# A change to a kernel

A Trainium2 kernel in raw Bass. Each change is traced through the code before it is run; then its result is given, and at the end why.

## The inputs

From the reference program:

~~~python
D_MODEL = 1024
BATCH = 1
SEQ = 256
DEPTH = 1
CHUNK = 64
Q_BLOCK = 128
POOL_WINDOWS = (2, 4, 8, 16)
N_POOL_GROUPS = len(POOL_WINDOWS)
POOL_WIDTH = D_MODEL // 2
POOL_GROUP = POOL_WIDTH // N_POOL_GROUPS
N_HEADS = 4
HEAD_DIM = D_MODEL // 16
V_HEAD_DIM = 2 * HEAD_DIM
QK_WIDTH = N_HEADS * 2 * HEAD_DIM
ATTN_WIDTH = N_HEADS * V_HEAD_DIM
ROT_DIM = HEAD_DIM // 4
ROPE_THETA = 500000.0
N_BRANCHES = 2
IN_WIDTH = POOL_WIDTH + 2 * QK_WIDTH + ATTN_WIDTH + N_BRANCHES * D_MODEL
N_EXPERTS = 32
TOP_K = 4
D_EXPERT = D_MODEL
SWIGLU_LIMIT = 7.0
SWIGLU_ALPHA = 1.702
NORM_EPS = 1e-6
kernel_name = "hybrid_pool_diffattn_moe_block"
_drawn_inputs = setup_inputs
def setup_inputs(seed: int = 0) -> dict:
    key = jax.random.key(seed)
    ks = jax.random.split(key, 26)
    f32 = jnp.float32
    nrm = lambda k, shape, sc: jax.random.normal(k, shape, f32) * sc
    L, D, E, F = DEPTH, D_MODEL, N_EXPERTS, D_EXPERT
    return {
        "x": nrm(ks[0], (BATCH, SEQ, D), 1.0),
        "mix_norm_g": 1.0 + nrm(ks[1], (L, D), 0.05),
        "w_in": nrm(ks[2], (L, D, IN_WIDTH), D ** -0.5),
        "b_branch_gate": nrm(ks[3], (L, N_BRANCHES * D), 0.02),
        "pool_w": nrm(ks[4], (L, N_POOL_GROUPS, POOL_GROUP, POOL_GROUP), POOL_GROUP ** -0.5),
        "pool_scale": 1.0 + nrm(ks[5], (L, POOL_WIDTH), 0.1),
        "pool_up": nrm(ks[6], (L, POOL_WIDTH, D), POOL_WIDTH ** -0.5),
        "q_norm_g": 1.0 + nrm(ks[7], (L, HEAD_DIM), 0.05),
        "k_norm_g": 1.0 + nrm(ks[8], (L, HEAD_DIM), 0.05),
        "lambda_q1": nrm(ks[9], (L, HEAD_DIM), 0.1),
        "lambda_k1": nrm(ks[10], (L, HEAD_DIM), 0.1),
        "lambda_q2": nrm(ks[11], (L, HEAD_DIM), 0.1),
        "lambda_k2": nrm(ks[12], (L, HEAD_DIM), 0.1),
        "subln_g": 1.0 + nrm(ks[13], (L, V_HEAD_DIM), 0.05),
        "attn_up": nrm(ks[14], (L, ATTN_WIDTH, D), ATTN_WIDTH ** -0.5),
        "w_out": nrm(ks[15], (L, D, D), D ** -0.5),
        "ffn_norm_g": 1.0 + nrm(ks[16], (L, D), 0.05),
        "router_w": nrm(ks[17], (L, D, E), D ** -0.5),
        "router_b": nrm(ks[18], (L, E), 0.01),
        "exp_w_gate": nrm(ks[19], (L, E, D, F), D ** -0.5),
        "exp_b_gate": nrm(ks[20], (L, E, F), 0.02),
        "exp_w_up": nrm(ks[21], (L, E, D, F), D ** -0.5),
        "exp_b_up": nrm(ks[22], (L, E, F), 0.02),
        "exp_w_down": nrm(ks[23], (L, E, F, D), F ** -0.5),
        "exp_b_down": nrm(ks[24], (L, E, D), 0.02),
    }
def setup_inputs(seed=0):
    import zlib
    import numpy as np
    out = dict(_drawn_inputs(seed))
    spreads = {}
    factors = {'b_branch_gate': 3.16,
     'lambda_k1': 5.419,
     'exp_b_gate': 7.054,
     'exp_b_up': 8.0,
     'exp_b_down': 6.691}
    for name, (base, spread) in spreads.items():
        noise = np.random.default_rng([zlib.crc32(name.encode()), seed]).standard_normal(out[name].shape)
        drawn = base * np.exp(spread * noise) if base else spread * noise
        out[name] = __import__('jax').numpy.asarray(drawn.astype(out[name].dtype))
    for name, factor in factors.items():
        out[name] = (out[name] * factor).astype(out[name].dtype)
    return out
~~~

## The kernel

This version passes the check below. Parts that the changes do not touch are left out, as marked.

~~~python
from contextlib import ExitStack
import numpy as np
import concourse.bass as bass
from concourse import mybir
ALU = mybir.AluOpType
ACT = mybir.ActivationFunctionType
AX = mybir.AxisListType
F32 = mybir.dt.float32
F32R = mybir.dt.float32r
BF16 = mybir.dt.bfloat16
I32 = mybir.dt.int32
U32 = mybir.dt.uint32
P = 128
D = 1024
S = 256
NT = S // P
NC = D // P
HEADS, HD, VD = 4, 64, 128
QK = HEADS * 2 * HD
POOLW = 512
NG = 4
PAD = 16
CHUNK = 64
ROT = HD // 4
E = 32
TOPK = 4
F = 1024
EPS = 1e-6
LIMIT, ALPHA = 7.0, 1.702
LAM_INIT = 0.8 - 0.6
MASKED = -1e30
HALF = 512
SLOTS = 8
PIECE = NC * HALF
BLOCK = 64
ROUNDS = S // BLOCK
UNROLL = 4
STEPS = E // UNROLL
PIECES_PER_EXPERT = 6
ARENA = 16400
C_IDENT, C_TRI, C_ONES, C_IOTA, C_INV, C_COS, C_SIN, C_WIDTH = 0, 128, 256, 384, 448, 512, 528, 544
R_MIXG, R_BGATE, R_PSCALE, R_SUBLN, R_FFNG, R_ROWS = 0, 8, 24, 28, 29, 37
# ... lines 43 to 56 left out
def build(nc, A, consts, out):
    with ExitStack() as ctx:
        def sb(name, shape, dt=F32):
            return ctx.enter_context(nc.sbuf_tensor(name, shape, dt))
        def sem(name):
            return ctx.enter_context(nc.semaphore(name))
        ps = ctx.enter_context(nc.psum_tensor("ps", [P, 8, HALF], F32))
        with ExitStack() as same_place:
            ring_r = [same_place.enter_context(nc.sbuf_tensor(f"ring_r{k}", [P, PIECE], F32R)) for k in range(SLOTS)]
# ... lines 66 to 68 left out
        con = sb("con", [P, C_WIDTH])
# ... lines 70 to 72 left out
        with nc.sbuf_tensor("arena_r", [P, ARENA], F32R) as arena_r:
            pass
        arena = sb("arena", [P, ARENA])
        ident = con[:, C_IDENT:C_IDENT + P]
# ... lines 77 to 79 left out
        taken = [0]
        def part(n):
            at = taken[0]
            taken[0] += n
            assert taken[0] <= ARENA, taken[0]
            return arena[:, at:at + n]
        places = {}
        hT = part(NC * S).rearrange("p (c s) -> p c s", c=NC)
        places["q"] = taken[0]
        qT = part(HEADS * S).rearrange("p (h s) -> p h s", h=HEADS)
        places["k"] = taken[0]
        kT = part(HEADS * S).rearrange("p (h s) -> p h s", h=HEADS)
        places["gate"] = taken[0]
        gate = part(2 * NC * S).rearrange("p (c s) -> p c s", c=2 * NC)
        vtok = part(NT * 512).rearrange("p (t c) -> p t c", t=NT)
        places["u"] = taken[0]
        uT = part(NG * (S + PAD)).rearrange("p (g s) -> p g s", g=NG)
        places["p"] = taken[0]
        pT = part(NG * S).rearrange("p (g s) -> p g s", g=NG)
        sums = part(2 * (S + PAD)).rearrange("p (b s) -> p b s", b=2)
# ... lines 100 to 104 left out
        def pair(hi, lo, chunks):
            return tuple(arena_r[:, a:a + chunks * S].rearrange("p (c s) -> p c s", c=chunks) for a in (hi, lo))
        o_split = pair(places["q"], places["k"], HEADS)
        y_split = pair(places["u"], places["p"], NG)
        m_split = pair(places["gate"], places["gate"] + NC * S, NC)
        prow = otok_flat[:, 0:P]
        lamv = otok_flat[:, P:P + 4 * HD].rearrange("p (i d) -> p i d", i=4)
        squares = prob.rearrange("p b m s -> p b (m s)")
        junk = gate[:, NC:, :].rearrange("p (t c) s -> p t (c s)", t=NT)
        first_end = taken[0]
        gq = part(HD)
        gk = part(HD)
# ... lines 117 to 119 left out
        h2 = hT.rearrange("p c s -> p (c s)").rearrange("p (t d) -> p t d", t=NT)
        taken[0] = NC * S
        x2T = part(NC * S).rearrange("p (c s) -> p c s", c=NC)
        h_in = part(2 * NC * BLOCK).rearrange("p (b c h s) -> p b c h s", b=2, c=4, h=2)
        h_got = part(HALF)
        g1 = part(HALF)
        sig = part(HALF)
        gs = part(HALF)
        u1 = part(HALF)
        act_out = part(HALF)
        actT = part(NC * BLOCK).rearrange("p (c h s) -> p c h s", c=4, h=2)
        y_e = part(HALF)
        pickT = part(S)
        pick = part(2 * NT * BLOCK).rearrange("p (b t s) -> p b t s", b=2, t=NT)
        pickw = part(2 * NT * 2 * BLOCK).rearrange("p (b t h s) -> p b t h s", b=2, t=NT, h=2)
        this_e = part(2 * 3 * BLOCK).rearrange("p (b k s) -> p b k s", b=2, k=3)
        bias_rows = part(D)
        rank_tab = part(NT * (ROUNDS + 1) * E).rearrange("p (t n) -> p t n", t=NT)
        comb_tab = part(NT * (ROUNDS + 1) * E).rearrange("p (t n) -> p t n", t=NT)
        places["eq4"] = taken[0]
        eq4 = part(NT * TOPK * E).rearrange("p (t k e) -> p t k e", t=NT, k=TOPK)
        eq4w = part(NT * TOPK * E).rearrange("p (t k e) -> p t k e", t=NT, k=TOPK)
        logit = part(NT * E).rearrange("p (t e) -> p t e", t=NT)
        chosen = part(NT * E).rearrange("p (t e) -> p t e", t=NT)
        combf = part(NT * E).rearrange("p (t e) -> p t e", t=NT)
        ranks = part(NT * E).rearrange("p (t e) -> p t e", t=NT)
        junk2 = (actT.rearrange("p c h s -> p (c h s)"),
                 arena[:, places["eq4"]:places["eq4"] + HALF])
        logitT = g1[:, 0:S]
        assert taken[0] <= first_end, (taken[0], first_end)
        top = sb("top", [P, NT, 8])
        topi = sb("topi", [P, NT, 8], U32)
        topf = sb("topf", [P, NT, 8])
        topw = sb("topw", [P, NT, TOPK])
        junk_o = sb("junk_o", [P, VD])
        scrap = sb("scrap", [P, 2])
        mask_q = sb("mask_q", [1, P], BF16)
        mask_k = sb("mask_k", [1, CHUNK], BF16)
        zrow = sb("zrow", [1, HALF], BF16)
        rounds_i = sb("rounds_i", [1, 1], I32)
        ss = small[:, 0:2]
        rstd = small[:, 2:4]
        qss = small[:, 8:40].rearrange("p (i g) -> p i g", i=4)
        qrs = small[:, 40:72].rearrange("p (i g) -> p i g", i=4)
        lam2 = small[:, 136:138]
# ... lines 165 to 176 left out
        ropeb = sb("ropeb", [P, 8, 16])
        params = ([(gq, A["q_norm_g"][0:1, :].broadcast_to([P, HD])), (gk, A["k_norm_g"][0:1, :].broadcast_to([P, HD]))]
                  + [(lamv[:, i, :], A[n][0:1, :].broadcast_to([P, HD]))
                     for i, n in enumerate(("lambda_q1", "lambda_q2", "lambda_k1", "lambda_k2"))]
                  + [(poolw, A["pool_w"][0].rearrange("g c d -> c g d")),
                     (rw, A["router_w"][0].rearrange("(c p) e -> p c e", p=P)),
                     (rb, A["router_b"][0:1, :].broadcast_to([P, E]))])
        rows = [(R_MIXG, A["mix_norm_g"].rearrange("l (c p) -> (l c) p", p=P)),
                (R_BGATE, A["b_branch_gate"].rearrange("l (c p) -> (l c) p", p=P)),
# ... lines 186 to 188 left out
        PARAMS = len(params)
# ... lines 190 to 262 left out
        rounds_ready = sem("rounds_ready")
        pick_ready = sem("pick_ready")
        first_pick = sem("first_pick")
        gathered = sem("gathered")
        h_in_ready = sem("h_in_ready")
        g_ready = sem("g_ready")
        sig_ready = sem("sig_ready")
        act_ready = sem("act_ready")
        pick_T = sem("pick_T")
        pickT_ready = sem("pickT_ready")
        expert_step = sem("expert_step")
        hg_ready = sem("hg_ready")
        h_turned = sem("h_turned")
        act_T = sem("act_T")
        actT_ready = sem("actT_ready")
        y_ready = sem("y_ready")
        rows_zero = sem("rows_zero")
        bias_in = sem("bias_in")
        scattered = sem("scattered")
        out_ready = sem("out_ready")
        block = ctx.enter_context(nc.Block())
        w_in = A["w_in"][0].rearrange("(c p) n -> p c n", p=P)
        w_out = A["w_out"][0].rearrange("(c p) n -> p c n", p=P)
        def whole(w):
            return w.rearrange("(c p) n -> p c n", p=P)
        def cut(w, half):
            return w[:, :, HALF * half:HALF * (half + 1)]
        front = ([w_in[:, :, 512 + 512 * i:1024 + 512 * i] for i in range(3)] + [w_in[:, :, 0:512]]
                 + [w_in[:, :, 2048 + 512 * i:2560 + 512 * i] for i in range(2)]
                 + [whole(A["pool_up"][0])]
                 + [w_in[:, :, 3072 + 512 * i:3584 + 512 * i] for i in range(2)]
                 + [whole(A["attn_up"][0])] + [cut(w_out, 0), cut(w_out, 1)])
        Q_P, K_P, V_P, U_P, GA_P, PUP_P, GB_P, AUP_P, WO_P = 0, 1, 2, 3, 4, 6, 7, 9, 10
        FRONT = len(front)
        LAND, HIS, H_SLOT = 4, 3, 7
        SPLIT = [K_P, V_P, U_P, GA_P, GA_P + 1, PUP_P, GB_P, GB_P + 1, AUP_P, WO_P, WO_P + 1]
        BY_GPSIMD = (GA_P, GA_P + 1, PUP_P, GB_P)
        def hi_slot(n):
            return LAND + SPLIT.index(n) % HIS
        GB1, WO1 = GB_P + 1, WO_P + 1
        ORDER = [GB1 % LAND, H_SLOT, AUP_P % LAND, hi_slot(AUP_P), WO_P % LAND, hi_slot(WO_P), WO1 % LAND, hi_slot(WO1)]
        LEFT_BY = [GB1, GB1, AUP_P, AUP_P, WO_P, WO_P, WO1, WO1]
        assert sorted(ORDER) == list(range(SLOTS))
        BEFORE = [len([n for n in range(FRONT) if n % LAND == k]) for k in ORDER]
        def as_chunks(ap, wide):
            return ap.rearrange("p (c n) -> p c n", c=4 if wide else NC)
        def front_slot(n, wide=False):
            return as_chunks(ring[:, n % LAND, :], wide)
        def split_piece(n):
            return ring_r[hi_slot(n)][:], ring_r[n % LAND][:]
        def split_slot(n, wide=False):
            return tuple(as_chunks(ap, wide) for ap in split_piece(n))
        def slot(n):
            return as_chunks(ring[:, ORDER[n % SLOTS], :], True)
        h_split = tuple(ring_r[H_SLOT][:, NC * S * i:NC * S * (i + 1)].rearrange("p (c s) -> p c s", c=NC)
                        for i in range(2))
        PARTS = 4
        def lo_count(n, q):
            if n in BY_GPSIMD:
                return w_lo_pool, PARTS * BY_GPSIMD.index(n) + q + 1
            return w_lo, PARTS * [k for k in SPLIT if k not in BY_GPSIMD].index(n) + q + 1
        def quarter(ap, q):
            return ap[:, PIECE // PARTS * q:PIECE // PARTS * (q + 1)]
        units = [(t, h) for t in range(NT) for h in range(HEADS)]
        STEPS_ATT = len(units) + 2
        LATE = 3
# ... lines 329 to 333 left out
        def strip_bank(s):
            return ps[:, strip_no[s] % 2, :]
        def strip_wait(eng, s):
            eng.wait_ge(strip_done, strip_no[s] + 1)
        def strip_release(ins, s):
            ins.then_inc(strip_free[strip_no[s] % 2], 1)
        def strip_read(eng, s):
            eng.wait_ge(strip_free[strip_no[s] % 2], strip_no[s] // 2 + 1)
        def front_piece_free(eng, n):
            last = {Q_P: ("qkv", 1), K_P: ("qkv", 3), V_P: ("qkv", 5), U_P: ("u", 3), GA_P: ("gate", 3),
                    GA_P + 1: ("gate", 7), PUP_P: ("pup", NC - 1), GB_P: ("gate", 11), GB_P + 1: ("gate", 15),
                    AUP_P: ("aup", NC - 1)}
            if n in last:
                strip_wait(eng, last[n])
            else:
                eng.wait_ge(wo_done, 2 + n - WO_P + 1)
        @block.sync
        def _(sp):
            for t in range(NT):
                sp.dma_start(xt[:, t, :], A["x"][0, P * t:P * (t + 1), :]).then_inc(x_in[t], 16)
            for r0, src in rows:
                sp.dma_start(prow[r0:r0 + src.shape[0], :], src).then_inc(rows_in, 16)
            for n, src in enumerate(front):
                if n == 1:
                    for dst, par in params:
                        sp.dma_start(dst, par).then_inc(par_in, 16)
                if n >= LAND:
                    front_piece_free(sp, n - LAND)
                sp.dma_start(front_slot(n, wide=src.shape[1] == 4), src).then_inc(slot_in[n % LAND], 16)
                if n == GB_P + 1:
                    sp.wait_ge(qk_T, 4)
                    for t in range(NT):
                        sp.dma_start(xt[:, t, :], A["x"][0, P * t:P * (t + 1), :]).then_inc(x_again, 16)
            def expert_pieces(step, at, first=False):
                for j in range(UNROLL):
                    for m, name in enumerate(("exp_w_gate", "exp_w_up", "exp_w_down")):
                        w = A[name][0].rearrange("e (h p c) n -> p e h (c n)", h=2, p=P)
                        for half in range(2):
                            n = PIECES_PER_EXPERT * j + 2 * m + half
                            if first and n < SLOTS:
                                front_piece_free(sp, LEFT_BY[n])
                            else:
                                sp.wait_ge(piece_done, at * (UNROLL * PIECES_PER_EXPERT) + (n - SLOTS + 1))
                            src = w[:, bass.ds(step * UNROLL + j, 1), half:half + 1, :]
                            src = src.rearrange("p e h n -> p (e h n)")
                            sp.dma_start(ring[:, ORDER[n % SLOTS], :], src).then_inc(slot_in[ORDER[n % SLOTS]], 16)
            expert_pieces(0, 0, first=True)
            with sp.Fori(1, STEPS) as step:
                expert_pieces(step, step)
            sp.wait_ge(rounds_ready, 1)
            rounds = sp.value_load(rounds_i[0:1, 0:1], min_val=1, max_val=ROUNDS)
            with sp.If(rounds > 1):
                with sp.Fori(1, rounds) as r:
                    with sp.Fori(0, STEPS) as step:
                        expert_pieces(step, r * STEPS + step)
            for t in range(NT):
                for half in range(2):
                    part_cols = slice(HALF * half, HALF * (half + 1))
                    sp.wait_ge(out_ready, 2 * t + half + 1)
                    sp.dma_start(out[0, P * t:P * (t + 1), part_cols], xt[:, t, part_cols]).then_inc(out_done, 16)
            sp.wait_ge(out_done, 16 * 2 * NT)
        @block.tensor
        def _(pe):
            mm, tr = nc.tensor.matmul, nc.tensor.transpose
            ALL = slice(None)
            def piece_wait(n):
                pe.wait_ge(slot_in[n % LAND], 16 * (n // LAND + 1))
            def split_wait(n, q):
                pe.wait_ge(w_hi, PARTS * SPLIT.index(n) + q + 1)
                pe.wait_ge(*lo_count(n, q))
            def mm3(dst, a, b, start, stop):
                mm(dst, a[0], b[1], start=start, stop=False)
                mm(dst, a[1], b[0], start=False, stop=False)
                return mm(dst, a[0], b[0], start=False, stop=stop)
            def both(ops, *at):
                return tuple(ap[at] for ap in ops)
            def strip_start(s):
                n = strip_no[s]
                if n >= 2:
                    pe.wait_ge(strip_free[n % 2], n // 2)
            pe.wait_ge(con_in, 16)
            pe.wait_ge(rows_in, 16 * 5)
            tr(ps[:, 0, 0:R_ROWS], prow[0:R_ROWS, :], ident[0:R_ROWS, 0:R_ROWS]).then_inc(cols_T, 1)
            for t in range(NT):
                pe.wait_ge(h_ready, t + 1)
# ... lines 419 to 451 left out
            def by_channel(s, piece, cc):
                strip_start(s)
                columns = slice(P * cc, P * (cc + 1))
                dst = strip_bank(s)[:, 0:S]
                for c in range(NC):
                    if cc == 0 and c % 2 == 0:
                        split_wait(piece, c // 2)
                    last = mm3(dst, both(split_slot(piece), ALL, c, columns), both(h_split, ALL, c),
                               start=(c == 0), stop=(c == NC - 1))
                last.then_inc(strip_done, 1)
            def u_strip(g):
                by_channel(("u", g), U_P, g)
            def gate_strip(c):
                by_channel(("gate", c), (GA_P if c < NC else GB_P) + (c % NC) // 4, c % 4)
            def group_maps():
                pe.wait_ge(par_in, 16 * PARAMS)
                pe.wait_ge(pooled, NG)
                for i in range(2):
                    s = ("group", i)
                    strip_start(s)
                    for g in range(2):
                        last = mm(strip_bank(s)[:, S * g:S * (g + 1)], poolw[:, 2 * i + g, :], pT[:, 2 * i + g, :],
                                  start=True, stop=True)
                    last.then_inc(strip_done, 1)
# ... lines 476 to 521 left out
            def up(kind, piece, src):
                for m in range(NC):
                    strip_start((kind, m))
                    for k in range(4):
                        if m == 0:
                            split_wait(piece, k)
                        last = mm3(strip_bank((kind, m))[:, 0:S],
                                   both(split_slot(piece, wide=True), ALL, k, slice(P * m, P * (m + 1))),
                                   both(src, ALL, k), start=(k == 0), stop=(k == 3))
                    last.then_inc(strip_done, 1)
# ... lines 532 to 547 left out
            def project(t, half):
                for m in range(NC):
                    if t == 0 and half == 0:
                        pe.wait_ge(m_hi, m + 1)
                        pe.wait_ge(m_lo, m + 1)
                    if t == 0 and m % 2 == 0:
                        split_wait(WO_P + half, m // 2)
                    last = mm3(ps[:, 4 + 2 * t + half, :], both(m_split, ALL, m, slice(P * t, P * (t + 1))),
                               both(split_slot(WO_P + half), ALL, m), start=(m == 0), stop=(m == NC - 1))
                last.then_inc(wo_done, 1)
            def turn_stream(t):
                for q in range(2):
                    pe.wait_ge(x2_ready, 2 * t + q + 1)
                    for c in range(4):
                        last = tr(ps[:, 2 * t + q, P * c:P * (c + 1)],
                                  xt[:, t, P * (4 * q + c):P * (4 * q + c + 1)], ident)
                    last.then_inc(x2_T, 1)
# ... lines 565 to 573 left out
            for k in range(2):
                for c in range(4):
                    last = mm(ps[E * c:E * (c + 1), 4, 0:S], rw[:, 4 * k + c, :], x2T[:, 4 * k + c, :],
                              start=(k == 0), stop=(k == 1))
            last.then_inc(logit_done, 1)
            pe.wait_ge(logitT_ready, 1)
            for t in range(NT):
                last = tr(ps[:, 6 + t, 0:P], logitT[:, P * t:P * (t + 1)], ident)
            last.then_inc(logit_T, 1)
            pe.wait_ge(zero_row, 1)
            for b in range(4):
                mm(ps[:, b, :], zrow[:, 0:P], zrow[:], start=True, stop=True)
            pe.wait_ge(chosen_ready, 1)
            mm(ps[:, 5, 0:E], tri, chosen[:, 0, :], start=True, stop=True)
            mm(ps[:, 5, E:2 * E], ones, chosen[:, 0, :], start=True, stop=False)
            mm(ps[:, 5, E:2 * E], tri, chosen[:, 1, :], start=False, stop=True).then_inc(rank_done, 1)
            for t in range(NT):
                last = mm(ps[0:1, 7, 0:E], ones[:, 0:1], chosen[:, t, :], start=(t == 0), stop=(t == NT - 1))
            last.then_inc(rank_done, 1)
            def gather(buf):
                for t in range(NT):
                    for half in range(2):
                        last = mm(ps[BLOCK * half:BLOCK * (half + 1), 6, :], pick[:, buf, t, :],
                                  h2[:, t, HALF * half:HALF * (half + 1)], start=(t == 0), stop=(t == NT - 1))
                last.then_inc(gathered, 1)
            def turn(bank, src):
                for c in range(4):
                    last = tr(ps[:, bank, P * c:P * (c + 1)], src[:, P * c:P * (c + 1)], ident)
                return last
            def scatter(signal=None):
                for t in range(NT):
                    for half in range(2):
                        rows = slice(BLOCK * half, BLOCK * (half + 1))
                        last = mm(ps[:, 2 * t + half, :], pickT[rows, P * t:P * (t + 1)], y_e[rows, :],
                                  start=False, stop=True, skip_group_check=True)
                        if signal:
                            last.then_inc(signal, 1)
            pe.wait_ge(first_pick, 1)
            pe.wait_ge(h2_ready, 2 * NT)
            gather(0)
            pe.wait_ge(pick_ready, 1)
            pe.wait_ge(hg_ready, 1)
            turn(6, h_got).then_inc(h_turned, 1)
            pe.wait_ge(rows_zero, 1)
            pe.wait_ge(bias_in, 16 * 3)
            pe.wait_ge(rounds_ready, 1)
            rounds = pe.value_load(rounds_i[0:1, 0:1], min_val=1, max_val=ROUNDS)
            with pe.Fori(0, rounds) as r:
                with pe.Fori(0, STEPS) as step:
                    done = (r * STEPS + step) * UNROLL
                    landed = (r * STEPS + step) * (16 * UNROLL * PIECES_PER_EXPERT // SLOTS)
                    for j in range(UNROLL):
                        buf = j % 2
                        def product(k, bank, src):
                            n = PIECES_PER_EXPERT * j + k
                            pe.wait_ge(slot_in[ORDER[n % SLOTS]], landed + 16 * (BEFORE[n % SLOTS] + n // SLOTS + 1))
                            for c in range(4):
                                for half in range(2):
                                    last = mm(ps[BLOCK * half:BLOCK * (half + 1), bank, :], src[:, c, k % 2, :],
                                              slot(n)[:, c, HALF * half:HALF * (half + 1)],
                                              start=False, stop=(k % 2 == 1 and c == 3))
                            last.then_inc(piece_done, 1)
                        def biases(k, bank):
                            for half in range(2):
                                mm(ps[BLOCK * half:BLOCK * (half + 1), bank, :], this_e[:, buf, k, :],
                                   bias_rows[:, HALF * half:HALF * (half + 1)], start=True, stop=False)
                        biases(0, 4)
                        pe.wait_ge(h_in_ready, done + (j + 1))
                        product(0, 4, h_in[:, buf])
                        product(1, 4, h_in[:, buf])
                        pe.wait_ge(y_ready, done + (j + 1))
                        pe.wait_ge(pickT_ready, done + (j + 1))
                        scatter()
                        biases(1, 5)
                        product(2, 5, h_in[:, buf])
                        product(3, 5, h_in[:, buf])
                        pe.wait_ge(pick_ready, done + (j + 2))
                        gather(1 - buf)
                        pe.wait_ge(act_ready, done + (j + 1))
                        turn(7, act_out).then_inc(act_T, 1)
                        for t in range(NT):
                            last = tr(ps[:, 5, P * t:P * (t + 1)], pickw[:, buf, t].rearrange("p h s -> p (h s)"), ident)
                        last.then_inc(pick_T, 1)
                        pe.wait_ge(hg_ready, done + (j + 2))
# ... lines 658 to 661 left out
                        product(5, 7, actT)
            pe.wait_ge(pickT_ready, rounds * E + 1)
            pe.wait_ge(y_ready, rounds * E + 1)
            scatter(signal=scattered)
        @block.scalar
        def _(act):
            fn = nc.scalar.activation
            act.dma_start(con[:], consts).then_inc(con_in, 16)
            act.dma_start(gain[:], A["ffn_norm_g"].rearrange("l (h p c) -> p (l h) c", h=2, p=P)).then_inc(gain_in, 16)
            act.wait_ge(zero_col, 1)
# ... lines 672 to 678 left out
            def hi_part(n, q):
                k = SPLIT.index(n)
                if q == 0:
                    act.wait_ge(slot_in[n % LAND], 16 * (n // LAND + 1))
                    if k >= HIS:
                        front_piece_free(act, SPLIT[k - HIS])
                hi, _lo = split_piece(n)
                nc.scalar.copy(quarter(hi, q), quarter(ring[:, n % LAND, :], q)).then_inc(w_hi, 1)
            def hi_parts(n):
                for q in range(PARTS):
                    hi_part(n, q)
            for t in range(NT):
                for q in range(2):
                    act.wait_ge(hT_ready, 2 * t + q + 1)
                    place = (slice(None), slice(4 * q, 4 * q + 4), slice(P * t, P * (t + 1)))
                    nc.scalar.copy(h_split[0][place], hT[place]).then_inc(h_hi, 1)
            hi_parts(K_P)
            for i in range(4):
# ... lines 697 to 722 left out
            def u_copy(g):
                s = ("u", g)
                strip_wait(act, s)
                strip_release(nc.scalar.copy(uT[:, g, PAD:], strip_bank(s)[:, 0:S]), s)
            def gate_e(c):
                s = ("gate", c)
                strip_wait(act, s)
                strip_release(fn(gate[:, c, :], strip_bank(s)[:, 0:S], ACT.Exp, bias=ngate[:, c:c + 1], scale=-1.0), s)
            def gate_sigmoid(c):
                s = ("gate", c)
                strip_wait(act, s)
                strip_release(fn(gate[:, c, :], strip_bank(s)[:, 0:S], ACT.Sigmoid, bias=bgate[:, c:c + 1]), s)
            def group_hi():
                for i in range(2):
                    s = ("group", i)
                    strip_wait(act, s)
                    if i == 0:
                        act.wait_ge(pooled, NG)
                    for g in range(2):
                        last = fn(y_split[0][:, 2 * i + g, :], strip_bank(s)[:, S * g:S * (g + 1)], ACT.Copy,
                                  scale=cols[:, R_PSCALE + 2 * i + g:R_PSCALE + 2 * i + g + 1])
                    last.then_inc(y_hi, 1)
# ... lines 745 to 750 left out
            for step in range(STEPS_ATT):
                b = step % 2
                if step < len(units):
# ... lines 754 to 756 left out
                    for m in range(2):
                        fn(prob[:, b, m, 0:keys], ps[:, 4 + 2 * b + m, 0:keys], ACT.Exp, bias=mx[:, b, m:m + 1],
                           scale=HD ** -0.5, accum_out=den[:, b, m:m + 1]).then_inc(exp_ready, 1)
                fill[step]()
                if step == STEPS_ATT - 2:
                    group_hi()
                if 1 <= step <= len(units):
                    t, h = units[step - 1]
                    act.wait_ge(diff_T, step)
                    nc.scalar.copy(diffT[:, (step - 1) % 2, 0:P * (t + 1)], ps[:, 2, 0:P * (t + 1)]).then_inc(diffT_ready, 1)
                if step >= 2:
                    t, h = units[step - 2]
                    act.wait_ge(o_done, step - 1)
                    nc.scalar.copy(otok[:, t, VD * h:VD * (h + 1)], ps[:, 3, 0:VD])
                    fn(junk_o[:], ps[:, 3, 0:VD], ACT.Square, accum_out=oss[:, step - 2:step - 1]).then_inc(o_ready, 1)
                for n, q in ahead[step]:
# ... lines 773 to 787 left out
            for m in range(NC):
                act.wait_ge(merged, m + 1)
                nc.scalar.copy(m_split[0][:, m, :], gate[:, NC + m, :]).then_inc(m_hi, 1)
            def squares2(t, half):
                act.wait_ge(x2_ready, 2 * t + half + 1)
                fn(junk2[half], xt[:, t, HALF * half:HALF * (half + 1)], ACT.Square,
                   accum_out=ss2[:, t, half:half + 1]).then_inc(x2_sq, 1)
            def root2(t):
                act.wait_ge(x2_var, t + 1)
                fn(rstd[:, t:t + 1], rstd[:, t:t + 1], ACT.Sqrt).then_inc(x2_std, 1)
            def turned(t):
                act.wait_ge(x2_T, 2 * t + 2)
                nc.scalar.copy(x2T[:, 4:8, P * t:P * (t + 1)],
                               ps[:, 2 * t + 1, :].rearrange("p (c s) -> p c s", c=4)).then_inc(x2T_odd, 1)
            squares2(0, 0)
            for k, name in enumerate(("exp_b_gate", "exp_b_up", "exp_b_down")):
                act.dma_start(bias_rows[E * k:E * (k + 1), :], A[name][0]).then_inc(bias_in, 16)
            squares2(0, 1)
            root2(0)
            squares2(1, 0)
            turned(0)
            turned(1)
            squares2(1, 1)
            root2(1)
            act.wait_ge(logit_done, 1)
            nc.scalar.copy(logitT, ps[:, 4, 0:S]).then_inc(logitT_ready, 1)
            act.wait_ge(top_ready, 1)
            fn(topw[:], topw[:], ACT.Exp).then_inc(top_exp, 1)
            act.wait_ge(gathered, 1)
            nc.scalar.copy(h_got, ps[:, 6, :]).then_inc(hg_ready, 1)
            act.wait_ge(rounds_ready, 1)
            rounds = act.value_load(rounds_i[0:1, 0:1], min_val=1, max_val=ROUNDS)
            with act.Fori(0, rounds) as r:
                with act.Fori(0, STEPS) as step:
                    done = (r * STEPS + step) * UNROLL
                    for j in range(UNROLL):
                        act.wait_ge(g_ready, done + (j + 1))
                        fn(sig, g1, ACT.Sigmoid, scale=ALPHA).then_inc(sig_ready, 1)
                        act.wait_ge(gathered, done + (j + 2))
                        nc.scalar.copy(h_got, ps[:, 6, :]).then_inc(hg_ready, 1)
                        act.wait_ge(act_T, done + (j + 1))
                        nc.scalar.copy(actT.rearrange("p c h s -> p (c h s)"), ps[:, 7, :]).then_inc(actT_ready, 1)
                        act.wait_ge(pick_T, done + (j + 1))
                        nc.scalar.copy(pickT, ps[:, 5, 0:S]).then_inc(pickT_ready, 1)
                        act.wait_ge(piece_done, done * PIECES_PER_EXPERT + (PIECES_PER_EXPERT * j + 6))
                        nc.scalar.copy(y_e, ps[:, 7, :]).then_inc(y_ready, 1)
        @block.gpsimd
        def _(pool):
            steps = [0]
            def own(ins):
                steps[0] += 1
                ins.then_inc(pool_step, 1)
                pool.wait_ge(pool_step, steps[0])
            gp = nc.gpsimd
            own(gp.memset(uT[:, :, 0:PAD], 0.0))
            gp.memset(mask_q[:, 0:CHUNK], 1.0).then_inc(mask_ready, 1)
            gp.memset(mask_q[:, CHUNK:], 0.0).then_inc(mask_ready, 1)
            gp.memset(mask_k[:], MASKED).then_inc(mask_ready, 1)
            pool.wait_ge(mask_ready, 3)
            gp.memset(zrow[:], 0.0).then_inc(zero_row, 1)
            pool.wait_ge(zero_row, 1)
            pool.wait_ge(con_in, 16)
            def lo_parts(n):
                hi, lo = split_piece(n)
                for q in range(PARTS):
                    pool.wait_ge(w_hi, PARTS * SPLIT.index(n) + q + 1)
                    gp.tensor_tensor(quarter(lo, q), quarter(ring[:, n % LAND, :], q), quarter(hi, q).bitcast(F32),
                                     ALU.subtract).then_inc(w_lo_pool, 1)
            lo_parts(BY_GPSIMD[0])
            for g in range(NG):
                if g == NG // 2:
                    lo_parts(BY_GPSIMD[1])
                strip_read(pool, ("u", g))
                cur = uT[:, g, :]
                for k in range(g + 1):
                    lo, shift = (2 << k) - 1, 1 << k
                    nxt = sums[:, k % 2, :]
                    own(gp.tensor_tensor(nxt[:, lo:], cur[:, lo:], cur[:, lo - shift:S + PAD - shift], ALU.add))
                    cur = nxt
                gp.tensor_scalar(pT[:, g, 16:], cur[:, PAD + 16:], 1.0 / (2 << g), None, ALU.mult)
                own(gp.tensor_tensor(pT[:, g, 0:16], cur[:, PAD:PAD + 16], con[:, C_INV + 16 * g:C_INV + 16 * g + 16],
                                     ALU.mult))
                gp.tensor_tensor(pT[:, g, :], pT[:, g, :], uT[:, g, PAD:], ALU.subtract).then_inc(pooled, 1)
            for n in BY_GPSIMD[2:]:
                lo_parts(n)
            for m in range(NC):
                pool.wait_ge(m_hi, m + 1)
                gp.tensor_tensor(m_split[1][:, m, :], gate[:, NC + m, :], m_split[0][:, m, :].bitcast(F32),
                                 ALU.subtract).then_inc(m_lo, 1)
            pool.wait_ge(wo_done, 1)
            gp.memset(y_e, 0.0).then_inc(y_ready, 1)
            pool.wait_ge(y_ready, 1)
            gp.memset(pickT, 0.0).then_inc(pickT_ready, 1)
            pool.wait_ge(pickT_ready, 1)
            gp.memset(bias_rows[3 * E:, :], 0.0).then_inc(rows_zero, 1)
        @block.vector
        def _(dve):
            v = nc.vector
            steps = [0]
            def own(ins):
                steps[0] += 1
                ins.then_inc(dve_step, 1)
                dve.wait_ge(dve_step, steps[0])
            def wide(col, shape, axis):
                return col.unsqueeze(axis).broadcast_to(shape)
            v.memset(scrap[:, 0:1], 1.0).then_inc(zero_col, 1)
            for t in range(NT):
                dve.wait_ge(x_sq, t + 1)
                v.tensor_scalar(rstd[:, t:t + 1], ss[:, t:t + 1], 1.0 / D, EPS, ALU.mult, ALU.add).then_inc(x_var, 1)
            for t in range(NT):
                dve.wait_ge(x_std, t + 1)
# ... lines 899 to 912 left out
            def minus(dst, whole_ap, hi):
                return v.tensor_tensor(dst, whole_ap, hi.bitcast(F32), ALU.subtract)
            def lo_part(n, q):
                dve.wait_ge(w_hi, PARTS * SPLIT.index(n) + q + 1)
                hi, lo = split_piece(n)
                minus(quarter(lo, q), quarter(ring[:, n % LAND, :], q), quarter(hi, q)).then_inc(w_lo, 1)
            def lo_parts(n):
                for q in range(PARTS):
                    lo_part(n, q)
            for t in range(NT):
                for q in range(2):
                    dve.wait_ge(h_hi, 2 * t + q + 1)
                    place = (slice(None), slice(4 * q, 4 * q + 4), slice(P * t, P * (t + 1)))
                    minus(h_split[1][place], hT[place], h_split[0][place]).then_inc(h_lo, 1)
            lo_parts(K_P)
            dve.wait_ge(par_in, 16 * PARAMS)
            own(v.tensor_tensor(lamv[:, 0:2, :], lamv[:, 0:2, :], lamv[:, 2:4, :], ALU.mult))
            v.tensor_reduce(lam2, lamv[:, 0:2, :], AX.X, ALU.add).then_inc(lam_sum, 1)
            for i in range(4):
                w, t = divmod(i, NT)
# ... lines 933 to 935 left out
                own(v.tensor_reduce(qss[:, i, :], squares[:, i % 2, :].rearrange("p (g d) -> p g d", d=HD), AX.X, ALU.add))
                v.tensor_scalar(qrs[:, i, :], qss[:, i, :], 1.0 / HD, EPS, ALU.mult, ALU.add).then_inc(qk_var, 1)
                dve.wait_ge(qk_std, i + 1)
                own(v.reciprocal(qrs[:, i, :], qrs[:, i, :]))
# ... lines 940 to 948 left out
                own(v.tensor_tensor(z[:, :, 0:8], z[:, :, 0:8], ropeb[:, :, 0:8], ALU.subtract))
                v.tensor_tensor(z[:, :, 8:16], z[:, :, 8:16], ropeb[:, :, 8:16], ALU.add).then_inc(qk_ready, 1)
            lo_parts(U_P)
            for t in range(NT):
# ... lines 953 to 958 left out
            def sigmoid_rest(c):
                strip_read(dve, ("gate", c))
                own(v.tensor_scalar(gate[:, c, :], gate[:, c, :], 1.0, None, ALU.add))
                return v.reciprocal(gate[:, c, :], gate[:, c, :])
            for step in range(len(units)):
# ... lines 964 to 974 left out
                v.scalar_tensor_tensor(out=diff[:, b, 0:keys], in0=prob[:, b, 0, 0:keys], scalar=den[:, b, 0:1],
                                       in1=prob[:, b, 1, 0:keys], op0=ALU.mult, op1=ALU.add).then_inc(diff_ready, 1)
            for i in range(2):
                s = ("group", i)
# ... lines 979 to 985 left out
            dve.wait_ge(o_ready, len(units))
            v.tensor_scalar(ors, oss, 1.0 / VD, EPS, ALU.mult, ALU.add).then_inc(o_var, 1)
            def head_norms():
                dve.wait_ge(o_std, 1)
                own(v.reciprocal(ors, ors))
                for t in range(NT):
                    z = otok[:, t, :].rearrange("p (h d) -> p h d", h=HEADS)
                    v.tensor_tensor(z, z, wide(ors[:, HEADS * t:HEADS * (t + 1)], [P, HEADS, VD], 2),
                                    ALU.mult).then_inc(o_normed, 1)
# ... lines 995 to 1004 left out
            for t in range(NT):
                dve.wait_ge(o_hi, t + 1)
                part_t = (slice(None), slice(None), slice(P * t, P * (t + 1)))
                v.scalar_tensor_tensor(out=o_split[1][part_t], in0=ps[:, 2 + t, :].rearrange("p (h s) -> p h s", h=HEADS),
                                       scalar=subln8, in1=o_split[0][part_t].bitcast(F32), op0=ALU.mult,
                                       op1=ALU.subtract).then_inc(o_lo, 1)
            lo_parts(WO_P)
            for m in range(NC):
# ... lines 1013 to 1016 left out
                strip_read(dve, s)
                v.tensor_tensor(gate[:, NC + m, :], gate[:, m, :], gate[:, NC + m, :], ALU.add).then_inc(merged, 1)
            lo_parts(WO_P + 1)
            dve.wait_ge(x_again, 16 * NT)
            def residual(t, half):
                dve.wait_ge(wo_done, 2 * t + half + 1)
                z = xt[:, t, HALF * half:HALF * (half + 1)]
                v.tensor_tensor(z, z, ps[:, 4 + 2 * t + half, :], ALU.add).then_inc(x2_ready, 1)
            def normed(t):
                dve.wait_ge(x2_sq, 2 * t + 2)
                own(v.tensor_tensor(ss[:, t:t + 1], ss2[:, t, 0:1], ss2[:, t, 1:2], ALU.add))
                v.tensor_scalar(rstd[:, t:t + 1], ss[:, t:t + 1], 1.0 / D, EPS, ALU.mult, ALU.add).then_inc(x2_var, 1)
                dve.wait_ge(x2_std, t + 1)
                own(v.reciprocal(rstd[:, t:t + 1], rstd[:, t:t + 1]))
                for half in range(2):
                    part_cols = slice(HALF * half, HALF * (half + 1))
                    v.tensor_scalar(h2[:, t, part_cols].rearrange("q (c p) -> q p c", c=4),
                                    xt[:, t, part_cols].rearrange("q (p c) -> q p c", c=4), rstd[:, t:t + 1], None,
                                    ALU.mult).then_inc(h2_ready, 1)
            def turned(t):
                dve.wait_ge(x2_T, 2 * t + 1)
                v.tensor_copy(x2T[:, 0:4, P * t:P * (t + 1)],
                              ps[:, 2 * t, :].rearrange("p (c s) -> p c s", c=4)).then_inc(x2T_even, 1)
            residual(0, 0)
            residual(0, 1)
            normed(0)
            v.tensor_tensor(rw, rw, wide(cols[:, R_FFNG:R_FFNG + NC], [P, NC, E], 2), ALU.mult).then_inc(rw_ready, 1)
            residual(1, 0)
            turned(0)
            residual(1, 1)
            turned(1)
            normed(1)
            dve.wait_ge(logit_T, 1)
            own(v.tensor_reduce(logit, ps[:, 6:8, 0:P].rearrange("p t (g e) -> p t e g", g=4), AX.X, ALU.add))
            for t in range(NT):
                last = v.scalar_tensor_tensor(out=logit[:, t, :], in0=logit[:, t, :], scalar=rstd[:, t:t + 1], in1=rb,
                                              op0=ALU.mult, op1=ALU.add)
            own(last)
            for t in range(NT):
                last = v.max(top[:, t, :], logit[:, t, :])
            own(last)
            v.tensor_tensor(topw[:], top[:, :, 0:TOPK], top[:, :, 0:1].broadcast_to([P, NT, TOPK]),
                            ALU.subtract).then_inc(top_ready, 1)
            for t in range(NT):
                last = v.max_index(topi[:, t, :], top[:, t, :], logit[:, t, :])
# ... lines 1062 to 1066 left out
            own(last)
            v.tensor_reduce(chosen, eq4.rearrange("p t k e -> p t e k"), AX.X, ALU.add).then_inc(chosen_ready, 1)
            dve.wait_ge(top_exp, 1)
            own(v.tensor_reduce(psum4, topw[:], AX.X, ALU.add))
            own(v.reciprocal(psum4, psum4))
            own(v.tensor_tensor(topw[:], topw[:], wide(psum4, [P, NT, TOPK], 2), ALU.mult))
            dve.wait_ge(rank_done, 1)
            own(v.tensor_tensor(ranks, ps[:, 5, 0:2 * E].rearrange("p (t e) -> p t e", t=NT), chosen, ALU.mult))
            def rank_block(r):
                return v.tensor_scalar(rank_tab[:, :, E * r:E * (r + 1)], ranks, -1.0 - BLOCK * r, None, ALU.add)
            own(rank_block(0))
            def select(n, buf):
                for t in range(NT):
                    last = v.tensor_scalar(pick[:, buf, t, :], iota, rank_tab[:, t, bass.ds(n, 1)], None, ALU.is_equal)
                return last
            def weigh(n, buf):
                for t in range(NT):
                    v.tensor_scalar(pickw[:, buf, t], wide(iota, [P, 2, BLOCK], 1), rank_tab[:, t, bass.ds(n, 1)],
                                    comb_tab[:, t, bass.ds(n, 1)], ALU.is_equal, ALU.mult)
            def name_expert(e, buf):
                for k in range(3):
                    last = v.tensor_copy(this_e[:, buf, k, :],
                                         con[:, bass.ds(e + (C_IDENT + E * k), 1)].broadcast_to([P, BLOCK]))
                last.then_inc(pick_ready, 1)
            select(0, 0).then_inc(first_pick, 1)
            name_expert(0, 0)
            for r in range(1, ROUNDS + 1):
                last = rank_block(r)
            own(last)
            dve.wait_ge(rank_done, 2)
            own(v.tensor_reduce(cnt, ps[0:1, 7, 0:E], AX.X, ALU.max))
            own(v.tensor_scalar(cnt2[:, 0:1], cnt, float(BLOCK), 1.0, ALU.is_gt, ALU.add))
            own(v.scalar_tensor_tensor(out=cnt2[:, 1:2], in0=cnt, scalar=2.0 * BLOCK, in1=cnt2[:, 0:1],
                                       op0=ALU.is_gt, op1=ALU.add))
            v.scalar_tensor_tensor(out=rounds_i[:], in0=cnt, scalar=3.0 * BLOCK, in1=cnt2[:, 1:2],
                                   op0=ALU.is_gt, op1=ALU.add).then_inc(rounds_ready, 1)
            for t in range(NT):
                last = v.tensor_tensor(eq4w[:, t], eq4[:, t], wide(topw[:, t, :], [P, TOPK, E], 2), ALU.mult)
            own(last)
            own(v.tensor_reduce(combf, eq4w.rearrange("p t k e -> p t e k"), AX.X, ALU.add))
            own(v.tensor_copy(comb_tab.rearrange("p t (r e) -> p t r e", e=E),
                          combf.unsqueeze(2).broadcast_to([P, NT, ROUNDS + 1, E])))
            weigh(0, 0)
            def gathered_in(buf):
                v.tensor_tensor(h_in[:, buf], ps[:, 6, :].rearrange("p (c h s) -> p c h s", c=4, h=2),
                                wide(gain[:].rearrange("p h c -> p c h"), [P, 4, 2, BLOCK], 3),
                                ALU.mult).then_inc(h_in_ready, 1)
            dve.wait_ge(gain_in, 16)
# ... lines 1115 to 1140 left out
            for t in range(NT):
                for half in range(2):
                    dve.wait_ge(scattered, 2 * t + half + 1)
                    z = xt[:, t, HALF * half:HALF * (half + 1)]
                    v.tensor_tensor(z, z, ps[:, 2 * t + half, :], ALU.add).then_inc(out_ready, 1)
_INS = ["x", "mix_norm_g", "w_in", "b_branch_gate", "pool_w", "pool_scale", "pool_up", "q_norm_g", "k_norm_g",
        "lambda_q1", "lambda_k1", "lambda_q2", "lambda_k2", "subln_g", "attn_up", "w_out", "ffn_norm_g",
        "router_w", "router_b", "exp_w_gate", "exp_b_gate", "exp_w_up", "exp_b_up", "exp_w_down", "exp_b_down"]
def kernel(**inputs):
# ... lines 1150 to 1153 left out
    for name in _INS:
        a = np.ascontiguousarray(inputs[name])
        arrays["in_" + name] = a
        aps[name] = nc.dram_tensor("in_" + name, a.shape, mybir.dt.from_np(a.dtype), kind="ExternalInput").ap()
    arrays["shape_constants"] = shape_constants()
    consts = nc.dram_tensor("shape_constants", (P, C_WIDTH), F32, kind="ExternalInput").ap()
    out = nc.dram_tensor("out", (1, S, D), F32, kind="ExternalOutput").ap()
# ... lines 1161 to 1164 left out
~~~

## The check

Each version is built for the chip and then run in the instruction-level simulator with its race detector on. The run must end, and the outputs must be finite and agree with the reference within bounds. A version can fail by a data race, a semaphore race, a deadlock, NaN or inf, wrong values, a read of memory that it has not written, or a refusal by the build. The simulator fills memory that was never written with NaN and refuses most reads of bytes that still belong to an earlier tile.

## Change 1, to the kernel above

~~~diff
--- before.py
+++ after.py
@@ -132,8 +132,13 @@
         pickT = part(S)
         pick = part(2 * NT * BLOCK).rearrange("p (b t s) -> p b t s", b=2, t=NT)
         pickw = part(2 * NT * 2 * BLOCK).rearrange("p (b t h s) -> p b t h s", b=2, t=NT, h=2)
-        this_e = part(2 * 3 * BLOCK).rearrange("p (b k s) -> p b k s", b=2, k=3)
-        bias_rows = part(D)
+        places["expert"] = taken[0]
+        part(2 * P)
+        this_e = arena_r[:, places["expert"]:places["expert"] + 2 * P].rearrange("p (b h s) -> p b h s", b=2, h=2)
+        places["bias"] = taken[0]
+        part(3 * HALF)
+        bias_rows = arena_r[:, places["bias"]:places["bias"] + 3 * HALF].rearrange("p (k n) -> p k n", k=3)
+        of_expert = part(2 * E).rearrange("p (h e) -> p h e", h=2)
         rank_tab = part(NT * (ROUNDS + 1) * E).rearrange("p (t n) -> p t n", t=NT)
         comb_tab = part(NT * (ROUNDS + 1) * E).rearrange("p (t n) -> p t n", t=NT)
         places["eq4"] = taken[0]
@@ -146,6 +151,7 @@
         junk2 = (actT.rearrange("p c h s -> p (c h s)"),
                  arena[:, places["eq4"]:places["eq4"] + HALF])
         logitT = g1[:, 0:S]
+        bias_raw = arena[:, taken[0]:taken[0] + 3 * HALF].rearrange("p (k n) -> p k n", k=3)
         assert taken[0] <= first_end, (taken[0], first_end)
         top = sb("top", [P, NT, 8])
         topi = sb("topi", [P, NT, 8], U32)
@@ -276,8 +282,9 @@
         act_T = sem("act_T")
         actT_ready = sem("actT_ready")
         y_ready = sem("y_ready")
-        rows_zero = sem("rows_zero")
         bias_in = sem("bias_in")
+        bias_hi = sem("bias_hi")
+        bias_lo = sem("bias_lo")
         scattered = sem("scattered")
         out_ready = sem("out_ready")
         block = ctx.enter_context(nc.Block())
@@ -614,8 +621,8 @@
             pe.wait_ge(pick_ready, 1)
             pe.wait_ge(hg_ready, 1)
             turn(6, h_got).then_inc(h_turned, 1)
-            pe.wait_ge(rows_zero, 1)
-            pe.wait_ge(bias_in, 16 * 3)
+            pe.wait_ge(bias_hi, 1)
+            pe.wait_ge(bias_lo, 2)
             pe.wait_ge(rounds_ready, 1)
             rounds = pe.value_load(rounds_i[0:1, 0:1], min_val=1, max_val=ROUNDS)
             with pe.Fori(0, rounds) as r:
@@ -631,12 +638,11 @@
                                 for half in range(2):
                                     last = mm(ps[BLOCK * half:BLOCK * (half + 1), bank, :], src[:, c, k % 2, :],
                                               slot(n)[:, c, HALF * half:HALF * (half + 1)],
-                                              start=False, stop=(k % 2 == 1 and c == 3))
+                                              start=False, stop=(k % 2 == 1 and c == 3), skip_group_check=True)
                             last.then_inc(piece_done, 1)
                         def biases(k, bank):
-                            for half in range(2):
-                                mm(ps[BLOCK * half:BLOCK * (half + 1), bank, :], this_e[:, buf, k, :],
-                                   bias_rows[:, HALF * half:HALF * (half + 1)], start=True, stop=False)
+                            mm(ps[:, bank, :], this_e[:, buf].rearrange("p h s -> p (h s)"), bias_rows[:, k, :],
+                               start=True, stop=False, skip_group_check=True)
                         biases(0, 4)
                         pe.wait_ge(h_in_ready, done + (j + 1))
                         product(0, 4, h_in[:, buf])
@@ -801,7 +807,10 @@
                                ps[:, 2 * t + 1, :].rearrange("p (c s) -> p c s", c=4)).then_inc(x2T_odd, 1)
             squares2(0, 0)
             for k, name in enumerate(("exp_b_gate", "exp_b_up", "exp_b_down")):
-                act.dma_start(bias_rows[E * k:E * (k + 1), :], A[name][0]).then_inc(bias_in, 16)
+                for row in range(4):
+                    half = row // 2
+                    act.dma_start(bias_raw[E * row:E * (row + 1), k, :],
+                                  A[name][0][:, HALF * half:HALF * (half + 1)]).then_inc(bias_in, 16)
             squares2(0, 1)
             root2(0)
             squares2(1, 0)
@@ -809,6 +818,8 @@
             turned(1)
             squares2(1, 1)
             root2(1)
+            act.wait_ge(bias_in, 16 * 12)
+            nc.scalar.copy(bias_rows, bias_raw).then_inc(bias_hi, 1)
             act.wait_ge(logit_done, 1)
             nc.scalar.copy(logitT, ps[:, 4, 0:S]).then_inc(logitT_ready, 1)
             act.wait_ge(top_ready, 1)
@@ -879,7 +890,12 @@
             pool.wait_ge(y_ready, 1)
             gp.memset(pickT, 0.0).then_inc(pickT_ready, 1)
             pool.wait_ge(pickT_ready, 1)
-            gp.memset(bias_rows[3 * E:, :], 0.0).then_inc(rows_zero, 1)
+            pool.wait_ge(bias_hi, 1)
+            for half in range(2):
+                low = slice(BLOCK * half + E, BLOCK * (half + 1))
+                gp.tensor_tensor(bias_rows[low], bias_raw[low], bias_rows[low].bitcast(F32),
+                                 ALU.subtract).then_inc(bias_lo, 1)
+                pool.wait_ge(bias_lo, half + 1)
         @block.vector
         def _(dve):
             v = nc.vector
@@ -1040,6 +1056,8 @@
             residual(0, 0)
             residual(0, 1)
             normed(0)
+            by_row = ident.rearrange("p (h q e) -> p h q e", h=2, q=2)
+            own(v.tensor_tensor(of_expert, by_row[:, :, 0, :], by_row[:, :, 1, :], ALU.add))
             v.tensor_tensor(rw, rw, wide(cols[:, R_FFNG:R_FFNG + NC], [P, NC, E], 2), ALU.mult).then_inc(rw_ready, 1)
             residual(1, 0)
             turned(0)
@@ -1084,10 +1102,7 @@
                     v.tensor_scalar(pickw[:, buf, t], wide(iota, [P, 2, BLOCK], 1), rank_tab[:, t, bass.ds(n, 1)],
                                     comb_tab[:, t, bass.ds(n, 1)], ALU.is_equal, ALU.mult)
             def name_expert(e, buf):
-                for k in range(3):
-                    last = v.tensor_copy(this_e[:, buf, k, :],
-                                         con[:, bass.ds(e + (C_IDENT + E * k), 1)].broadcast_to([P, BLOCK]))
-                last.then_inc(pick_ready, 1)
+                v.tensor_copy(this_e[:, buf], of_expert[:, :, bass.ds(e, 1)].broadcast_to([P, 2, BLOCK])).then_inc(pick_ready, 1)
             select(0, 0).then_inc(first_pick, 1)
             name_expert(0, 0)
             for r in range(1, ROUNDS + 1):
~~~

### Trace

1. The diff in order.
 - Layout: `this_e` becomes an F32R view [P,2,64] per buffer (256 columns in all). `bias_rows` becomes F32R [P,3,512]. `of_expert` [P,2,32] is new.
 - `bias_raw` is laid at `taken[0]` without `part`.
 - Semaphores: `rows_zero` goes; `bias_hi` and `bias_lo` come.
 - PE: the entry waits change. `biases` becomes one 128-row matmul per bank (4, 5, and 7 presumably in the lines left out). The products get `skip_group_check=True`.
 - ACT: twelve DMAs into `bias_raw`, a wait for 192, one copy to F32R.
 - Pool: the memset is replaced by two subtractions.
 - DVE: `of_expert` is built once, and `name_expert` is one copy.

2. Offsets. Second-phase parts start at 2048: x2T to 4096, h_in 5120, h_got 5632, g1 6144, sig 6656, gs 7168, u1 7680, act_out 8192, actT 8704, y_e 9216, pickT 9472, pick 9728, pickw 10240. Then this_e to 10496, bias_rows 12032, of_expert 12096, rank_tab 12416, comb_tab 12736, eq4 12992, eq4w 13248, four tables of 64 to 13504. `bias_raw` takes 13504 to 15040. `junk2[1]` is 12736 to 13248, exactly eq4 and eq4w, so it stays clear of `bias_raw`.

3. Does `bias_raw` cover something live, since the assert compares only 13504 with `first_end`? First-phase parts printed reach 11872 (hT 2048, q 3072, k 4096, gate 8192, vtok 9216, uT 10304, pT 11328, sums 11872). Lines 100 to 104 are left out. Their uses show prob as 2x2x256 = 1024, diff and diffT as two buffers of 256 columns, otok as 2x512. If all lie in the arena, `first_end` is at least 11872 + 3072 = 14944. The possible overlap is then gq (14944 to 15008) and the first half of gk. Both are gains of the q/k norms, dead by then. If rw and rb follow gq and gk, as the left-out lines 117 to 119 suggest, they begin at 15072 or later. The live router weights are untouched; the remaining uncertainty is only in unseen lines.

4. Is the old content finished when those bytes are overwritten? ACT issues the DMAs after `squares2(0, 0)`, which waits `x2_ready` 1; DVE increments that after `wo_done` 1. PE reaches `wo_done` only after attention, the up projections and the merge, which depend on the last reads of prob, diff, diffT and otok. `bias_rows` (over y_lo, sums and part of prob) is written later still. `of_expert` lies over prob and is written by DVE after `normed(0)`. All ordered.

5. Contents of `bias_raw`. Row blocks 0 to 3 have `half = row // 2`: partitions 0-31 and 32-63 hold columns 0-511, partitions 64-127 hold columns 512-1023. Three tensors times four blocks fill all 128 partitions and all three k. Twelve DMAs give 192, and `act.wait_ge(bias_in, 16 * 12)` asks for 192. The Trainium skill's page on DMA warns that partial counts prove nothing when several DMAs share a semaphore; here the full total is awaited, so every byte has landed before the copy reads.

6. The split. ACT copies all rows to F32R, then `bias_hi` is 1. Pool waits for it, with `low` = 32:64 and then 96:128, and writes raw minus hi in place. Output and second input are the same bytes element by element, and the other rows keep hi. Pool touches only SBUF. PE waits `bias_hi` 1 and `bias_lo` 2; only those two instructions raise `bias_lo`, with a wait after each. Closed for both data and semaphore order.

7. The selector. `of_expert[p,h,e]` = ident[p,64h+e] + ident[p,64h+32+e], which is 1 at p = 64h+e and p = 64h+32+e. `this_e[:, buf]` repeats it over 64 columns. Output row 64h+s is therefore hi plus lo of half h of expert e's bias: for h=0, e=0 partitions 0 and 32; for h=1, e=31 partitions 95 and 127. Correct values. 0 and 1 are exact, and hi plus lo restores the bias about as `mm3` does for weights. Both operands are F32R and each was produced by an instruction writing F32R.

8. Could DVE read `ident` before it lands? PE waits `con_in` 16 before its first transpose, and DVE has by then waited on PE results such as `wo_done`. Ordered. `own` puts a wait between writing `of_expert` and the first `name_expert` copy.

9. Does the index in `name_expert` stay in range? The loop calls are in lines 1115 to 1140, left out. Formerly an e of 32 stayed inside `con`; now e must be 0 to 31. Correct expert choice across rounds required that already: 32 would pick the wrong bias at a round's start. If 32 occurred only for the prefetch after the last expert, the read would lie in finite arena bytes (rank_tab) and no product would use it; whether the builder objects cannot be told.

10. PSUM. Per expert, `biases(0, 4)` now starts bank 4 over all 128 partitions. The Trainium skill's PSUM page says a first matmul clears bits over the whole bank in the quadrants it writes, then sets them, so products with `start=False` on rows 0:64 and 64:128 accumulate onto the bias. The old form cleared each half, the same result. The region opened differs from the regions stopped, which a group check could refuse; both the opening and the products carry `skip_group_check=True`.

11. Bank reuse. For j=0 in the first trip, bank 4 was last read by ACT for logitT, and PE waited `logitT_ready`. For later j, PE waited `act_ready`, which follows the DVE's read of bank 4. Bank 5 is restarted after `pickT_ready`, bank 5's reader. The `piece_done` count stays six per expert: 24 per step, 192 per round.

12. `this_e` reuse. One copy replaces three, still one `pick_ready` increment, now on the only writer. PE waits at 1, then done+j+2 as before, so buffer order is unchanged.

13. Deadlock? ACT's new wait needs only its own DMAs. Pool's wait needs ACT after `root2(1)`, which needs DVE's `normed(1)`; DVE does not wait there for Pool's bias work. PE's logits precede its bias waits, and ACT's copy precedes `logit_done`. No cycle. `rows_zero` has no remaining printed user.

14. Weighing. Values, order and counts close. The riskiest new access is the unreserved `bias_raw`; the widths inferred in step 3 place rw beyond it, and the `x2_ready` chain of step 4 orders the overwrite. Less certain are the unseen `name_expert` index and the unseen layout lines. A pass is forecast.

Verdict before the run: it passes the check (chance of passing: 82 in 100).

### Result

The version passed the check. It also gave the right result on a Trainium2 chip.

## Why change 1 passed

A near version failed with a data race:

~~~text
RaceCondition: Serialization hazard (Pool instruction with Q7 core 2 writing SBUF partitions 32-47 then Pool instruction with Q7 core 0 writing SBUF partitions 32-47): the earlier instruction is Pool instruction #58 and engine Pool is only synchronized with Pool instructions through #57 when the current instruction issues; two Q7 cores both reading, or both writing, the same 16 SBUF partitions at the same time can corrupt data and hang the Pool engine (seen on trn2 hardware). Make the Pool engine wait for the earlier instruction's completion before it issues the current one.
Earlier instruction:
[cut]
~~~

From that version to this one:

~~~diff
--- before.py
+++ after.py
@@ -890,4 +890,5 @@
             pool.wait_ge(y_ready, 1)
             gp.memset(pickT, 0.0).then_inc(pickT_ready, 1)
+            pool.wait_ge(pickT_ready, 1)
             pool.wait_ge(bias_hi, 1)
             for half in range(2):
@@ -895,4 +896,5 @@
                 gp.tensor_tensor(bias_rows[low], bias_raw[low], bias_rows[low].bitcast(F32),
                                  ALU.subtract).then_inc(bias_lo, 1)
+                pool.wait_ge(bias_lo, half + 1)
         @block.vector
         def _(dve):
~~~

The easiest place to break is Pool's first subtraction, which follows the full-height `gp.memset(pickT, 0.0)`. That memset starts at partition 0, so core 2 writes 32-47. The subtraction uses `low` = 32:64, and cores are counted from the operand's start, so core 0 writes 32-47. The near version's message names that crossing: core 2, then core 0, both writing 32-47. The printed part does not name the instructions, but the code leaves one pair: only the first subtraction starts at partition 32, and in the near version the `pickT` memset is the one earlier Pool instruction whose completion Pool does not await before it, directly or through another engine.

The Trainium skill's GPSIMD page supports it, saying that consecutive Pool instructions are no barrier between cores.

`pool.wait_ge(pickT_ready, 1)` is that wait; `bias_hi` comes from ACT and says nothing about the memset. In the kernel before the change the same line stood before `gp.memset(bias_rows[3 * E:, :], 0.0)`, whose start of 96 shifts cores likewise.

The other added line, `pool.wait_ge(bias_lo, half + 1)`, separates subtractions on 32-63 and 96-127, which share no partitions. Removing it alone was not run.

The trace in hindsight. The forecast was right. Step 6 decided data and semaphore order on Pool ("with a wait after each") but never asked about core mapping or the `pickT` wait, the place the near version broke.

Step 9 is false in "(rank_tab)": at e = 32, half 0 reads column 12064, inside `of_expert`; only half 1 reads 12096, in `rank_tab`.

Step 11 is false for j = 0 of the first trip in "after `pickT_ready`, bank 5's reader": value 1 comes from Pool's memset. DVE's `ranks` read is covered by `rounds_ready`.

Steps 3, 9 and part of 11 rested on left-out lines. The pass settles, for the simulator and this run, the layout and index doubts.

To carry over. When a Pool instruction is replaced by one with a different start partition, recount which core touches each 16 partitions against the preceding Pool instruction, and check that a wait on that instruction's own completion stands between them.
